# Partial-sum tiles of the seven-product (Strassen-Winograd) input projections: running sums kept in the tiles that hold the first product

A Trainium2 kernel in Tile, reviewed for correctness before it was run.

## The reference

~~~python
import jax, jax.numpy as jnp
from jax import lax
import numpy as np
D_MODEL = 1024
BATCH = 1
SEQ = 1024
DEPTH = 1
A_HEADS = 16
A_KV_HEADS = 2
A_HEAD_DIM = 64
A_GROUP = A_HEADS // A_KV_HEADS
A_WIDTH = A_HEADS * A_HEAD_DIM
A_KV_WIDTH = A_KV_HEADS * A_HEAD_DIM
WINDOW = 128
BLOCK = 128
ROPE_THETA = 10000.0
B_HEADS = 4
B_QK_WIDTH = D_MODEL // 2
B_V_WIDTH = D_MODEL
B_KEY_DIM = B_QK_WIDTH // B_HEADS
B_VAL_DIM = B_V_WIDTH // B_HEADS
GATE_RANK = 16
GATE_TAU = 16.0
CHUNK = 64
EPS = 1e-5
NEG_INF = -1e30
IN_SPLITS = (A_WIDTH, A_KV_WIDTH, A_KV_WIDTH, A_WIDTH,
             B_QK_WIDTH, B_QK_WIDTH, B_V_WIDTH, B_V_WIDTH,
             GATE_RANK,
             D_MODEL, D_MODEL)
IN_WIDTH = (2 * A_WIDTH + 2 * A_KV_WIDTH + 2 * B_QK_WIDTH + 2 * B_V_WIDTH
            + GATE_RANK + 2 * D_MODEL)
kernel_name = 'hybrid_swa_sink_gla_gated_block'
def rms_norm(x, w):
    xf = x.astype(jnp.float32)
    y = xf * lax.rsqrt(jnp.mean(xf * xf, axis=-1, keepdims=True) + EPS)
    return (y * w.astype(jnp.float32)).astype(x.dtype)
def rope(x, positions):
    half = A_HEAD_DIM // 2
    inv_freq = ROPE_THETA ** (-jnp.arange(half, dtype=jnp.float32) / half)
    ang = positions.astype(jnp.float32)[..., None] * inv_freq
    cos = jnp.cos(ang)[:, :, None, :]
    sin = jnp.sin(ang)[:, :, None, :]
    xf = x.astype(jnp.float32)
    x1, x2 = xf[..., :half], xf[..., half:]
    return jnp.concatenate([x1 * cos - x2 * sin, x2 * cos + x1 * sin], axis=-1).astype(x.dtype)
def sliding_window_attention(q, k, v, sinks):
    bsz, t = q.shape[0], q.shape[1]
    nb = t // BLOCK
    qb = q.reshape(bsz, nb, BLOCK, A_KV_HEADS, A_GROUP, A_HEAD_DIM)
    kb = k.reshape(bsz, nb, BLOCK, A_KV_HEADS, A_HEAD_DIM)
    vb = v.reshape(bsz, nb, BLOCK, A_KV_HEADS, A_HEAD_DIM)
    pad = ((0, 0), (1, 0), (0, 0), (0, 0), (0, 0))
    keys = jnp.concatenate([jnp.pad(kb, pad)[:, :-1], kb], axis=2)
    vals = jnp.concatenate([jnp.pad(vb, pad)[:, :-1], vb], axis=2)
    s = jnp.einsum('bnqhgd,bnkhd->bnhgqk', qb, keys).astype(jnp.float32) * (A_HEAD_DIM ** -0.5)
    qi = jnp.arange(BLOCK)[:, None]
    ki = jnp.arange(2 * BLOCK)[None, :]
    rel = qi + BLOCK - ki
    band = (rel >= 0) & (rel < WINDOW)
    blk = jnp.arange(nb)[:, None, None]
    valid = band[None] & ((blk > 0) | (ki >= BLOCK)[None])
    s = jnp.where(valid[None, :, None, None], s, NEG_INF)
    sink = jnp.broadcast_to(
        sinks.astype(jnp.float32).reshape(A_KV_HEADS, A_GROUP)[None, None, :, :, None, None],
        s.shape[:-1] + (1,))
    p = jax.nn.softmax(jnp.concatenate([s, sink], axis=-1), axis=-1)[..., :-1]
    o = jnp.einsum('bnhgqk,bnkhd->bnqhgd', p.astype(v.dtype), vals)
    return o.reshape(bsz, t, A_WIDTH)
def gated_linear_attention(q, k, v, log_a):
    bsz, t = q.shape[0], q.shape[1]
    n = t // CHUNK
    def chunks(a):
        return a.astype(jnp.float32).reshape(bsz, n, CHUNK, B_HEADS, -1).transpose(0, 1, 3, 2, 4)
    qc = chunks(q) * (B_KEY_DIM ** -0.5)
    kc, vc = chunks(k), chunks(v)
    b = jnp.cumsum(chunks(log_a), axis=3)
    b_last = b[:, :, :, -1:, :]
    q_e = qc * jnp.exp(b)
    k_e = kc * jnp.exp(-b)
    k_s = kc * jnp.exp(b_last - b)
    causal = jnp.tril(jnp.ones((CHUNK, CHUNK), dtype=bool))
    att = jnp.where(causal, jnp.einsum('bnhid,bnhjd->bnhij', q_e, k_e), 0.0)
    o_intra = jnp.einsum('bnhij,bnhjv->bnhiv', att, vc)
    inc = jnp.einsum('bnhjd,bnhjv->bnhdv', k_s, vc)
    decay = jnp.exp(b_last[:, :, :, 0, :])
    def step(state, inp):
        dec, dS = inp
        return dec[..., None] * state + dS, state
    s0 = jnp.zeros((bsz, B_HEADS, B_KEY_DIM, B_VAL_DIM), jnp.float32)
    _, states = lax.scan(step, s0, (decay.transpose(1, 0, 2, 3), inc.transpose(1, 0, 2, 3, 4)))
    states = states.transpose(1, 0, 2, 3, 4)
    o = o_intra + jnp.einsum('bnhid,bnhdv->bnhiv', q_e, states)
    return o.transpose(0, 1, 3, 2, 4).reshape(bsz, t, B_HEADS, B_VAL_DIM)
def setup_inputs(seed: int = 0) -> dict:
    key = jax.random.key(seed)
    ks = jax.random.split(key, 13)
    f32 = jnp.float32
    def lin(k, shape, fan_in):
        return jax.random.normal(k, shape, f32) * (fan_in ** -0.5)
    x = jax.random.normal(ks[0], (BATCH, SEQ, D_MODEL), f32)
    positions = jnp.broadcast_to(jnp.arange(SEQ, dtype=jnp.int32)[None, :], (BATCH, SEQ))
    norm_w = 1.0 + 0.02 * jax.random.normal(ks[1], (DEPTH, D_MODEL), f32)
    w_in = lin(ks[2], (DEPTH, D_MODEL, IN_WIDTH), D_MODEL)
    a_sinks = 0.5 * jax.random.normal(ks[3], (DEPTH, A_HEADS), f32)
    b_gate_up = lin(ks[4], (DEPTH, GATE_RANK, B_QK_WIDTH), GATE_RANK)
    b_gate_bias = 0.1 * jax.random.normal(ks[5], (DEPTH, B_QK_WIDTH), f32)
    b_out_norm_w = 1.0 + 0.02 * jax.random.normal(ks[6], (DEPTH, B_VAL_DIM), f32)
    w_a_proj = lin(ks[7], (DEPTH, A_WIDTH, D_MODEL), A_WIDTH)
    w_b_proj = lin(ks[8], (DEPTH, B_V_WIDTH, D_MODEL), B_V_WIDTH)
    w_out = lin(ks[9], (DEPTH, D_MODEL, D_MODEL), D_MODEL)
    final_norm_w = 1.0 + 0.02 * jax.random.normal(ks[10], (D_MODEL,), f32)
    return {'x': x, 'positions': positions, 'norm_w': norm_w, 'w_in': w_in,
            'a_sinks': a_sinks, 'b_gate_up': b_gate_up, 'b_gate_bias': b_gate_bias,
            'b_out_norm_w': b_out_norm_w, 'w_a_proj': w_a_proj, 'w_b_proj': w_b_proj,
            'w_out': w_out, 'final_norm_w': final_norm_w}
def reference(x, positions, norm_w, w_in, a_sinks, b_gate_up, b_gate_bias,
              b_out_norm_w, w_a_proj, w_b_proj, w_out, final_norm_w):
    bsz, t = x.shape[0], x.shape[1]
    offsets = [int(o) for o in np.cumsum(IN_SPLITS)[:-1]]
    for layer in range(DEPTH):
        h = rms_norm(x, norm_w[layer])
        proj = jnp.einsum('btd,de->bte', h, w_in[layer])
        (a_q, a_k, a_v, a_gate, b_q, b_k, b_v, b_gate, b_low,
         m_a, m_b) = jnp.split(proj, offsets, axis=-1)
        q = rope(a_q.reshape(bsz, t, A_HEADS, A_HEAD_DIM), positions)
        k = rope(a_k.reshape(bsz, t, A_KV_HEADS, A_HEAD_DIM), positions)
        v = a_v.reshape(bsz, t, A_KV_HEADS, A_HEAD_DIM)
        o_a = sliding_window_attention(q, k, v, a_sinks[layer]) * jax.nn.silu(a_gate)
        y_a = jnp.einsum('bte,ed->btd', o_a, w_a_proj[layer])
        gk = jnp.einsum('btr,re->bte', b_low, b_gate_up[layer]) + b_gate_bias[layer]
        log_a = jax.nn.log_sigmoid(gk.astype(jnp.float32)) / GATE_TAU
        o_b = gated_linear_attention(b_q.reshape(bsz, t, B_HEADS, B_KEY_DIM),
                                     b_k.reshape(bsz, t, B_HEADS, B_KEY_DIM),
                                     b_v.reshape(bsz, t, B_HEADS, B_VAL_DIM),
                                     log_a.reshape(bsz, t, B_HEADS, B_KEY_DIM))
        o_b = rms_norm(o_b.astype(x.dtype), b_out_norm_w[layer]).reshape(bsz, t, B_V_WIDTH)
        o_b = o_b * jax.nn.silu(b_gate)
        y_b = jnp.einsum('bte,ed->btd', o_b, w_b_proj[layer])
        merged = jax.nn.sigmoid(m_a) * y_a + jax.nn.sigmoid(m_b) * y_b
        x = x + jnp.einsum('btd,de->bte', merged, w_out[layer])
    return rms_norm(x, final_norm_w)
_drawn_inputs = setup_inputs
def setup_inputs(seed=0):
    import zlib
    import numpy as np
    out = dict(_drawn_inputs(seed))
    spreads = {}
    factors = {'norm_w': 4.05,
     'a_sinks': 64.0,
     'b_gate_bias': 4.073,
     'b_out_norm_w': 24.323,
     'final_norm_w': 8.497}
    for name, (base, spread) in spreads.items():
        noise = np.random.default_rng([zlib.crc32(name.encode()), seed]).standard_normal(out[name].shape)
        drawn = base * np.exp(spread * noise) if base else spread * noise
        out[name] = __import__('jax').numpy.asarray(drawn.astype(out[name].dtype))
    for name, factor in factors.items():
        out[name] = (out[name] * factor).astype(out[name].dtype)
    return out
~~~

## The kernel before

This version deadlocked:

~~~text
DeadlockException: Deadlock detected!
Tile wr_3878 (needed by I-3879, InstDMACopy from kernel.py::87) is waiting for a slot of tag 'wr' (without tag= or offset=, a tile's tag is its name) of pool 'wraw' (bufs=2); all of that tag's slots are held by wr_3686, wr_3785.
Tile u1_3019 (needed by I-3021, InstTensorTensor from kernel.py::373) is waiting for a slot of tag 'u1' (without tag= or offset=, a tile's tag is its name) of pool 'up_' (bufs=2); all of that tag's slots are held by u1_2847, u1_2848.
Tile sj_3151 (needed by I-3153, InstMatmult from kernel.py::332) is waiting for a slot of tag 'sj' (without tag= or offset=, a tile's tag is its name) of pool 'ps_sj' (bufs=6); all of that tag's slots are held by sj_2965, sj_2966, sj_3023, sj_3024, sj_3087, sj_3088.
Tile wh_3223 (needed by I-3225, InstTensorCopy from kernel.py::83) is waiting for a slot of tag 'wh' (without tag= or offset=, a tile's tag is its name) of pool 'wpart' (bufs=3); all of that tag's slots are held by wh_3137, wh_3215, wh_3219.
If the tiles on a line above must be live at the same time, raise bufs= for their tag or give some of them another tag.
  line 942, in kernel: with tile.TileContext(nc, **_TC) as tc:
~~~

Parts that the change does not touch are left out, as marked.

~~~python
from contextlib import ExitStack, contextmanager, nullcontext
import numpy as np
import concourse.bass as bass
import concourse.tile as tile
from concourse import mybir
from concourse._compat import with_exitstack
F32 = mybir.dt.float32
F32R = mybir.dt.float32r
I32 = mybir.dt.int32
AF = mybir.ActivationFunctionType
ALU = mybir.AluOpType
PSUM = bass.MemoryType.PSUM
DRAM = bass.MemoryType.DRAM
P = 128
T = 1024
D = 1024
NT = T // P
KT = D // P
TH = T // 512
EPS = 1e-5
NEG = -1e30
AH, AKV, AD = 16, 2, 64
BH, BK, BV = 4, 128, 256
RANK = 16
O_AQ, O_AK, O_AV, O_AG = 0, 1024, 1152, 1280
O_BQ, O_BK, O_BV, O_BG = 2304, 2816, 3328, 4352
O_LOW, O_MA, O_MB = 5376, 5392, 6416
C_ID, C_FREQ, C_LE, C_UP = 0, 128, 129, 257
C_KEEP, C_COLS = 257, 385
MAGIC = 12582912.0
def _constants():
# ... lines 32 to 37 left out
    c[:, C_FREQ] = freq[r % 32]
    return c
def _turn_parts(k):
    from fractions import Fraction
# ... lines 42 to 44 left out
    hi = Fraction(round(f * 4096), 4096)
    return float(hi), float(f - hi)
@with_exitstack
def layer_kernel(ctx: ExitStack, tc: tile.TileContext, consts, x, positions, norm_w, w_in, a_sinks,
                 b_gate_up, b_gate_bias, b_out_norm_w, w_a_proj, w_b_proj, w_out, final_norm_w, out):
    nc = tc.nc
    def pool_of(**kw):
        return tc.tile_pool(reuse_waits="tile", **kw)
# ... lines 53 to 66 left out
    def bank(tag):
        return psum[tag].tile([P, 512], F32, tag=tag, name=tag)
    psum["pj"] = pj
    sp_cum = spill.tile([BH * BK, T], F32, name="sp_cum")
    sp_oa = spill.tile([D, T], F32, name="sp_oa")
    sp_ob = spill.tile([D, T], F32, name="sp_ob")
    sp_ma = spill.tile([D, T], F32, name="sp_ma")
    sp_mb = spill.tile([D, T], F32, name="sp_mb")
    sp_bq = spill.tile([BH * BK, T], F32, name="sp_bq")
    sp_bk = spill.tile([BH * BK, T], F32, name="sp_bk")
    sp_bv = spill.tile([T, BH * BV], F32, name="sp_bv")
    sp_bg = spill.tile([BH * BV, T], F32, name="sp_bg")
    sp_t1 = spill.tile([D, T], F32, name="sp_t1")
    sp_rope = spill.tile([3, 32, T], F32, name="sp_rope")
# ... lines 81 to 84 left out
    def wtile(w, col):
        raw = wraw.tile([P, KT, P], F32, name="wr")
        nc.sync.dma_start(raw, w[:, col : col + P].rearrange("(k p) c -> p k c", p=P))
        h, l = (wpart.tile([P, KT * P], F32R, name=f"w{y}").rearrange("p (k c) -> p k c", k=KT) for y in "hl")
        split_w(raw, h, l)
        return [(h[:, 4 * i : 4 * i + 4, :], l[:, 4 * i : 4 * i + 4, :]) for i in range(2)]
    pace = []
    def half_product(p, w, m, start, stop):
# ... lines 93 to 97 left out
    def proj(w, m):
        p = bank("pj")
        for i in range(2):
            half_product(p, w[i], m[i], i == 0, i == 1)
        return p
    def rstd_of(pool, ss, n, width):
        r = pool.tile([P, width], F32, name="rstd")
        nc.gpsimd.tensor_scalar(r, ss, 1.0 / n, EPS, ALU.mult, ALU.add)
        nc.gpsimd.tensor_tensor(r, r, mhalf[:, :width], ALU.pow)
        return r
    big = ctx.enter_context(pool_of(name="big", bufs=1, side="right"))
    hctx = ExitStack()
    def slot(pool, tag, dt=F32R):
        return pool.tile([P, 4, 512], dt, tag=tag, name=tag)
    def halves():
        return [[[slot(big, f"o{4 * j + 2 * i + y}") for y in range(2)] for i in range(2)] for j in range(TH)]
    hT = halves()
    mwork = hctx.enter_context(pool_of(name="mwork", bufs=2, side="right"))
    gctx = ExitStack()
    rt = gctx.enter_context(pool_of(name="rt", bufs=1, side="right"))
    cst = const.tile([P, C_KEEP], F32, name="cst")
    ident = cst[:, C_ID : C_ID + P]
    le = cst[:, C_LE : C_LE + P]
    mhalf = const.tile([P, 8], F32, name="mhalf")
# ... lines 122 to 124 left out
    with ExitStack() as cx:
        xp = cx.enter_context(pool_of(name="xp", bufs=3, side="right"))
        xp1 = cx.enter_context(pool_of(name="xp1", bufs=1, side="right"))
        nwb = xp1.tile([P, D], F32, name="nwb")
        xts = [xp1.tile([P, D], F32, name=f"xt{t}") for t in range(NT)]
# ... lines 130 to 139 left out
        def token_tile(t):
            xt = xts[t]
            junk = xp.tile([P, D], F32, name="junk", bufs=1)
            ss = xp.tile([P, 1], F32, name="ss")
# ... lines 144 to 155 left out
        def m_half(c, w, th, tag="pj"):
# ... lines 157 to 159 left out
            m = mwork.tile([P, 512], F32, name="gt")
# ... lines 161 to 169 left out
                m_half(t - 4, w_first[t - 4], 0)
            token_tile(t)
    lp = gctx.enter_context(pool_of(name="lp", bufs=1, side="right"))
    rctx = ExitStack()
    rp = rctx.enter_context(pool_of(name="rp", bufs=1, side="right"))
    sctx = ExitStack()
    tp = sctx.enter_context(pool_of(name="tp", bufs=1))
    sr = sctx.enter_context(pool_of(name="sr", bufs=4))
    t1, t2, t3, t4 = ([tp.tile([P, 4, 512], F32R, name=f"t{i}{y}") for y in "hl"] for i in range(1, 5))
    b11, b21 = hT[0]
    b12, b22 = hT[1]
    def f(m, y, k):
        return m[y][:, k, :].bitcast(F32)
    def t_sums():
        with pool_of(name="tb", bufs=2) as tb:
            for k in range(4):
                def t_split(m, r):
                    nc.scalar.copy(m[0][:, k, :], r)
                    nc.vector.tensor_sub(m[1][:, k, :], r, f(m, 0, k))
                def difference(m, a, b):
                    r = tb.tile([P, 512], F32, name="tr")
                    r2 = tb.tile([P, 512], F32, name="tr2")
                    nc.vector.tensor_sub(r, f(a, 0, k), f(b, 0, k))
                    nc.vector.tensor_sub(r2, f(a, 1, k), f(b, 1, k))
                    nc.vector.tensor_add(r, r, r2)
                    t_split(m, r)
                    return r
                def less(m, a, r):
                    nc.vector.tensor_sub(r, f(a, 0, k), r)
                    nc.vector.tensor_add(r, r, f(a, 1, k))
                    t_split(m, r)
                r = difference(t1, b12, b11)
                less(t2, b22, r)
                less(t4, b21, r)
                difference(t3, b22, b12)
    nc.sync.dma_start(cst[:, P:], consts[:, P:C_KEEP])
    upf = rp.tile([P, P], F32, name="upf")
    nc.sync.dma_start(upf, consts[:, C_UP:])
    sinks = const.tile([P, AH], F32, name="sinks")
    nc.sync.dma_start(sinks, a_sinks.to_broadcast([P, AH]))
    pos = rt.tile([P, 256], I32, name="pos")
    for g in range(4):
        nc.sync.dma_start(pos[g * 32 : g * 32 + 32, :], positions[:, g * 256 : g * 256 + 256].to_broadcast([32, 256]))
    lwr = rp.tile([P, KT, RANK], F32, name="lwr")
    nc.sync.dma_start(lwr, w_in[:, O_LOW : O_LOW + RANK].rearrange("(k p) c -> p k c", p=P))
    lw = rp.tile([P, KT, P], F32R, name="lw")
    nc.vector.memset(lw[:, :, 2 * RANK :].bitcast(F32), 0.0)
    nc.vector.tensor_copy(lw[:, :, :RANK], lwr)
    nc.vector.tensor_sub(lw[:, :, RANK : 2 * RANK], lwr, lw[:, :, :RANK].bitcast(F32))
    gur = rp.tile([P, BH * BK], F32, name="gur")
    for g in range(8):
        nc.sync.dma_start(gur[g * 16 : g * 16 + 16, :], b_gate_up[0])
    gu = lp.tile([P, BH * BK], F32R, name="gu")
    gut = rp.tile([P, BH * BK], F32R, name="gut")
    nc.vector.tensor_copy(gut, gur)
    nc.vector.tensor_copy(gu[0:64, :], gut[0:64, :].bitcast(F32))
    nc.vector.tensor_sub(gu[64:128, :], gur[64:128, :], gut[64:128, :].bitcast(F32))
    gbias = lp.tile([P, BH], F32, name="gbias")
    nc.sync.dma_start(gbias, b_gate_bias[0].rearrange("(h e) -> e h", h=BH))
    bnw = lp.tile([P, 2], F32, name="bnw")
    nc.sync.dma_start(bnw, b_out_norm_w[0].rearrange("(v p) -> p v", p=P))
    nc.vector.tensor_scalar_mul(bnw, bnw, 0.25 * BK**-0.5)
    run = lp.tile([P, 512], F32, name="run")
    nc.gpsimd.memset(run, 1.0)
    nc.gpsimd.memset(run[:, ::P], 0.0)
    def m_tiles(cs, w=None):
        w = w or [wtile(w_in, O_MA + c * P) for c in cs]
        for th in range(TH):
            for c, wc in zip(cs, w):
                p = proj(wc, hT[th])
                m = mwork.tile([P, 512], F32, name="gt")
                nc.scalar.activation(m, p, AF.Tanh, scale=0.5)
                nc.sync.dma_start(sp_ma[c * P : (c + 1) * P, th * 512 : th * 512 + 512], m)
    fillers = list(range(4, 8))
    def silu2(pool, name, w, th, bufs=None):
        p = proj(w, hT[th])
        t = mwork.tile([P, 512], F32, name="gt")
        nc.scalar.activation(t, p, AF.Tanh, scale=0.5)
        g = pool.tile([P, 512], F32, name=name, bufs=bufs)
        nc.vector.scalar_tensor_tensor(g, t, 1.0, p, ALU.add, ALU.mult)
        return g
    for c in range(3):
        m_half(c, w_first[c], 1)
    t_sums()
    low = lp.tile([P, T], F32R, name="low")
    for th in range(TH):
        sl = slice(th * 512, th * 512 + 512)
        p = bank("av")
        for k in range(KT):
            for y in range(2):
                nc.tensor.matmul(p, lw[:, k, :], hT[th][k // 4][y][:, k % 4, :], start=k == 0 and y == 0,
                                 stop=k == KT - 1 and y == 1)
        for o in (0, 64):
            nc.scalar.copy(low[o : o + 32, sl], p[0:32, :])
            nc.vector.tensor_sub(low[o + 32 : o + 64, sl], p[0:32, :], low[0:32, sl].bitcast(F32))
    caus = const.tile([P, P], I32, name="caus")
    nc.vector.tensor_copy(caus, le)
    up = const.tile([P, 2, P], I32, name="up")
    for h in range(2):
        nc.vector.tensor_copy(up[:, h, :], upf)
    cend = const.tile([P, BH, 2 * NT], F32, name="cend")
    neg = const.tile([P, 1], F32, name="neg")
    nc.vector.memset(neg, NEG)
    m_tiles([3])
    rctx.close()
    c1.close()
    def rotary_tables():
        ang = rt.tile([P, 256], F32, name="ang")
        nc.vector.tensor_copy(ang, pos)
        nc.vector.tensor_scalar_mul(ang, ang, cst[:, C_FREQ : C_FREQ + 1])
        digits = []
        for i, k in enumerate((22, 11, 0)):
            d = rt.tile([P, 256], F32, name=f"dig{i}")
            nc.vector.tensor_scalar(d, ang, 2.0**-k, MAGIC, ALU.mult, ALU.add)
            nc.vector.tensor_scalar(d, d, MAGIC, None, ALU.subtract)
            nc.vector.scalar_tensor_tensor(ang, d, -(2.0**k), ang, ALU.mult, ALU.add)
            digits.append((d, *_turn_parts(k)))
        turns = rt.tile([P, 256], F32, name="turns")
        rnd = rt.tile([P, 256], F32, name="rnd")
        def reduce_turns():
            nc.vector.tensor_scalar(rnd, turns, MAGIC, None, ALU.add)
            nc.vector.tensor_scalar(rnd, rnd, MAGIC, None, ALU.subtract)
            nc.vector.tensor_sub(turns, turns, rnd)
        nc.vector.tensor_scalar_mul(turns, digits[0][0], digits[0][1])
        for d, hi, lo in digits[1:]:
            nc.vector.scalar_tensor_tensor(turns, d, hi, turns, ALU.mult, ALU.add)
        reduce_turns()
        for d, hi, lo in digits:
            nc.vector.scalar_tensor_tensor(turns, d, lo, turns, ALU.mult, ALU.add)
        hi0, lo0 = _turn_parts(0)
        nc.vector.scalar_tensor_tensor(turns, ang, hi0 + lo0, turns, ALU.mult, ALU.add)
        trig = [rt.tile([P, 256], F32, name=f"trig{i}") for i in range(3)]
        two_pi = float(np.float32(2 * np.pi))
        pi_lo = float(np.nextafter(np.float32(np.pi), np.float32(0)))
        for i in range(2):
            if i == 1:
                nc.vector.tensor_scalar(turns, turns, 0.25, None, ALU.add)
            reduce_turns()
            a = rt.tile([P, 256], F32, name="rad")
            nc.vector.tensor_scalar(a, turns, two_pi, pi_lo, ALU.mult, ALU.min)
            nc.vector.tensor_scalar(a, a, -pi_lo, None, ALU.max)
            nc.scalar.activation(trig[i], a, AF.Sin)
        nc.vector.tensor_scalar_mul(trig[2], trig[0], -1.0)
        for i in range(3):
            for g in range(4):
                nc.sync.dma_start(sp_rope[i, :, g * 256 : g * 256 + 256], trig[i][g * 32 : g * 32 + 32, :])
    slots = []
    def part(raw, n):
        if n == 256:
            slots.clear()
            h, l = (wpart.tile([P, KT * P], F32R, name=f"w{y}") for y in "hl")
        else:
            if not slots:
                two = [wpart.tile([P, KT * P], F32R, name=f"w{y}") for y in "hl"]
                slots.extend([[y[:, i * 512 : i * 512 + 512] for y in two] for i in (1, 0)])
            h, l = slots.pop()
        h, l = (y.rearrange("p (k c) -> p k c", k=4) for y in (h, l))
        split_w(raw, h, l)
        return h, l
    def token_product(p, w, m, t, start, stop):
        for k in range(4):
            for y, (i, j) in enumerate(((0, 0), (1, 0), (0, 1))):
                nc.tensor.matmul(p, m[i][:, k, t * P : t * P + P], w[j][:, k, :], start=start and k == 0 and y == 0, skip_group_check=True,
                                 stop=stop and k == 3 and y == 2)
    def seven_products(raw, tset, n, u_pool, dest, emit, order=None, early=None, fine=False, after=None):
        (a11, a21), (a12, a22) = raw
        b11, b21, t4, t2, t3, t1, b22 = tset
        nb = n // P
        w = {i: part(r, n) for i, r in ((1, a11), (2, a12), (6, a22))}
        nc.vector.tensor_add(a22, a21, a22)
        nc.vector.tensor_sub(a21, a11, a21)
        nc.vector.tensor_sub(a11, a22, a11)
        nc.vector.tensor_sub(a12, a12, a11)
        by = {1: (b11, a11), 2: (b21, a12), 3: (t2, a11), 4: (t1, a22), 5: (t3, a21), 6: (t4, a22), 7: (b22, a12)}
        x, u = {}, {}
        def like(p, o):
            return p.rearrange("p (t c) -> p t c", t=2) if len(o.shape) == 3 else p
        def product(i, b):
            if n == P:
                half_product(x[i][b], w[i], by[i][0], not order or i not in (3, 5, 7), not order or i not in (1, 3, 4))
            else:
                for t in range(2):
                    token_product(x[i][b][:, t * 256 : t * 256 + 256], w[i], by[i][0], 2 * b + t,
                                  t == 0 and (not order or i not in (3, 5, 7)),
                                  t == 1 and (not order or i not in (1, 3, 4)))
        def give(a, th, i, j):
            for b in range(nb):
                o = dest(a, th, b)
                nc.vector.tensor_add(o, like(u[i][b], o), like(x[j][b], o))
                emit(o, a, th, b)
        def ahead(i):
            if i not in w:
                w[i] = part(by[i][1], n)
        def alone(i, following=None):
            ahead(i)
            x[i] = [bank("sj") for b in range(nb)]
            for b in range(nb):
                product(i, b)
            if following:
                ahead(following)
        def total(name, i, j):
            o = [u_pool.tile([P, 512], F32, name=name) for b in range(nb)]
            for b in range(nb):
                nc.vector.tensor_add(o[b], u[i][b], x[j][b])
            return o
        def copied(name, i):
            o = [u_pool.tile([P, 512], F32, name=name) for b in range(nb)]
            for b in range(nb):
                nc.scalar.copy(o[b], x[i][b])
            return o
        if not order:
            alone(1)
            u[1] = copied("u1", 1)
            alone(2, 3)
            give(0, 0, 1, 2)
            alone(6)
            u[6] = copied("u6", 6)
            alone(3, 5)
            u[3] = total("u1", 1, 3)
            alone(5, 4)
            u[5] = total("u3", 3, 5)
            for b in range(nb):
                o = dest(1, 0, b)
                nc.vector.tensor_add(o, like(u[6][b], o), like(u[5][b], o))
                emit(o, 1, 0, b)
            alone(4, 7)
            u[4] = total("u1", 3, 4)
            give(1, 1, 5, 4)
            alone(7)
            give(0, 1, 4, 7)
            return
        for i in order:
            ahead(i)
            x[i] = x[{3: 1, 5: 1, 7: 4}[i]] if i in (3, 5, 7) else [bank("sj") for b in range(nb)]
            if i == 7 and fine:
                break
            for b in range(nb):
                product(i, b)
            if i in (1, 3, 5):
                u[i] = [u_pool.tile([P, 512], F32, name=f"u{i}") for b in range(nb)]
                for b in range(nb):
                    nc.scalar.copy(u[i][b], x[i][b])
                    if i == 3 and early:
                        early(u[i][b], 0, 1, b)
            if i == 2:
                give(0, 0, 1, 2)
            if i in (4, 5) and 4 in x and 5 in u:
                give(1, 1, 5, 4)
            if i in (5, 6) and 6 in x and 5 in u:
                give(1, 0, 5, 6)
            if i == 7:
                give(0, 1, 3, 7)
            if after:
                after(i)
        if fine:
            for b in range(nb):
                o = dest(0, 1, b)
                for t in range(2):
                    c = slice(t * 256, t * 256 + 256)
                    token_product(x[7][b][:, c], w[7], b22, 2 * b + t, False, t == 1)
                    nc.vector.tensor_add(o[:, t, :], u[3][b][:, c], x[7][b][:, c])
                    emit(o, 0, 1, b, (t,))
    sctx.enter_context(banks(sj=6))
    up_ = sctx.enter_context(pool_of(name="up_", bufs=2))
    def log_gate(hd, th):
        p = bank("pj")
        sl = slice(th * 512, th * 512 + 512)
        nc.tensor.matmul(p, gu[:, hd * BK : hd * BK + BK], low[:, sl], start=True, stop=True)
        gx = up_.tile([P, 512], F32, name="u3")
        ge = up_.tile([P, 512], F32, name="u1")
        bias = gbias[:, hd : hd + 1]
        nc.scalar.activation(ge, p, AF.Abs, bias=bias)
        nc.vector.tensor_scalar(gx, p, bias, 0.0, ALU.add, ALU.min)
        nc.scalar.activation(ge, ge, AF.Exp, scale=-1.0)
        nc.scalar.activation(ge, ge, AF.Ln, bias=1.0)
        nc.vector.tensor_sub(gx, gx, ge)
        nc.vector.tensor_tensor_scan(ge, run, gx, 0.0, ALU.mult, ALU.add)
        ends = cend[:, hd, th * 8 : th * 8 + 8]
        nc.vector.tensor_copy(ends, ge[:, 63::64])
        nc.vector.tensor_sub(gx.rearrange("p (n t) -> p n t", n=4), ge.rearrange("p (n t) -> p n t", n=4),
                             ends[:, ::2].rearrange("p (n t) -> p n t", t=1).to_broadcast([P, 4, P]))
        nc.sync.dma_start(sp_cum[hd * BK : hd * BK + BK, sl], gx)
    def pair(col, n, emit):
        raw = []
        for i in range(2):
            rows = w_in[i * 512 : i * 512 + 512, :]
            if n == P:
                r = sr.tile([P, 4, 256], F32, name="sraw")
                nc.sync.dma_start(r, rows[:, col : col + 256].rearrange("(k p) c -> p k c", p=P))
                raw.append([r[:, :, :P], r[:, :, P:]])
            else:
                raw.append([sr.tile([P, 4, 256], F32, name="sraw") for a in range(2)])
                for a in range(2):
                    c = col + a * n
                    nc.sync.dma_start(raw[i][a], rows[:, c : c + n].rearrange("(k p) c -> p k c", p=P))
        seven_products(raw, (b11, b21, t4, t2, t3, t1, b22), n, up_,
                       lambda a, th, b: up_.tile([P, 512], F32, name="c"), emit)
    def keep(sp, row, mode=None):
        def emit(c, a, th, b):
            if mode == "tanh":
                nc.scalar.activation(c, c, AF.Tanh, scale=0.5)
            elif mode == "silu":
                t = mwork.tile([P, 512], F32, name="gt")
                nc.scalar.activation(t, c, AF.Tanh, scale=0.5)
                nc.vector.scalar_tensor_tensor(c, t, 1.0, c, ALU.add, ALU.mult)
                nc.gpsimd.tensor_scalar_mul(c, c, bnw[:, a : a + 1])
            elif mode in ("up", "down"):
                t = mwork.tile([P, 512], F32, name="gt")
                r = row + a * P
                nc.sync.dma_start(t, sp_cum[r : r + P, th * 512 : th * 512 + 512])
                nc.scalar.activation(t, t, AF.Exp, scale=1.0 / 16.0 if mode == "up" else -1.0 / 16.0)
                nc.gpsimd.tensor_mul(c, c, t)
            if mode == "token":
                t = th * 512 + b * 256
                nc.sync.dma_start(sp[t : t + 256, row + a * BV : row + a * BV + BV].rearrange("(t p) c -> p t c", p=P),
                                  c.rearrange("p (t c) -> p t c", t=2))
            else:
                nc.sync.dma_start(sp[row + a * P : row + a * P + P, th * 512 : th * 512 + 512], c)
        return emit
    for c in range(0, 8, 2):
        pair(O_MB + c * P, P, keep(sp_mb, c * P, "tanh"))
        for th in range(TH):
            log_gate(c // 2, th)
        if c == 2:
            rotary_tables()
    for c in range(0, BH, 2):
        pair(O_BQ + c * P, P, keep(sp_bq, c * P, "up"))
        pair(O_BK + c * P, P, keep(sp_bk, c * P, "down"))
    for c in range(0, 8, 2):
        pair(O_BG + c * P, P, keep(sp_bg, c * P, "silu"))
    for c in range(0, BH, 2):
        pair(O_BV + c * BV, BV, keep(sp_bv, c * BV, "token"))
    sctx.close()
    gctx.close()
    with ExitStack() as c2:
        c2.enter_context(banks(sc=3, pt=1, av=2))
        ap0 = c2.enter_context(pool_of(name="ap0", bufs=1))
        aps = c2.enter_context(pool_of(name="aps", bufs=1))
        ap1 = c2.enter_context(pool_of(name="ap1", bufs=1))
        ap = c2.enter_context(pool_of(name="ap", bufs=3))
        cos = ap0.tile([P, T], F32, name="cos")
        sin = ap0.tile([P, T], F32, name="sin")
        for g in range(4):
            nc.sync.dma_start(cos[g * 32 : g * 32 + 32, :], sp_rope[1])
            nc.sync.dma_start(sin[g * 32 : g * 32 + 32, :], sp_rope[0 if g % 2 else 2])
        def rope(w, th):
            sl = slice(th * 512, th * 512 + 512)
            p = proj(w, hT[th])
            q = ap0.tile([P, 512], F32, name="q", bufs=2)
            nc.scalar.copy(q, p)
            qs = ap0.tile([P, 512], F32, name="qs", bufs=2)
            for g in range(4):
                o = (g ^ 1) * 32
                nc.sync.dma_start(qs[g * 32 : g * 32 + 32, :], q[o : o + 32, :])
            nc.gpsimd.tensor_mul(qs, qs, sin[:, sl])
            nc.gpsimd.tensor_mul(q, q, cos[:, sl])
            nc.gpsimd.tensor_add(q, q, qs)
            return q
        kk = [[(aps if g else ap0).tile([P, NT + 1, P], F32R, name=f"k{g}{x}") for x in "hl"] for g in range(AKV)]
        for g in range(AKV):
            for y in range(2):
                nc.gpsimd.memset(kk[g][y][:, NT, :].bitcast(F32), 0.0)
        w = wtile(w_in, O_AK)
        for th in range(TH):
            r = rope(w, th).rearrange("p (n t) -> p n t", n=4)[:, ::-1, :]
            sl = slice(NT - 4 - th * 4, NT - th * 4)
            for g in range(AKV):
                o = g * 64
                for o2 in (o, 64 - o):
                    nc.scalar.activation(kk[g][0][o2 : o2 + 64, sl, :], r[o : o + 64], AF.Copy, scale=AD**-0.5)
                for o2 in (o, 64 - o):
                    nc.vector.scalar_tensor_tensor(kk[g][1][o2 : o2 + 64, sl, :], r[o : o + 64], AD**-0.5,
                                                   kk[g][0][o : o + 64, sl, :].bitcast(F32), ALU.mult, ALU.subtract)
        vv = ap1.tile([P, NT, AKV, 2 * AD], F32R, name="vv")
        dv = ap1.tile([P, NT, AKV, 2 * AD], F32R, name="dv")
        vctx = ExitStack()
        vpool = vctx.enter_context(pool_of(name="vpool", bufs=1, side="right"))
        vfs = vpool.tile([P, NT + 1, AKV, AD], F32, name="vfs")
        nc.gpsimd.memset(vfs[:, 0], 0.0)
        w = wtile(w_in, O_AV)
        for th in range(TH):
            p = proj(w, hT[th])
            vt = ap0.tile([P, 512], F32, name="q", bufs=2)
            nc.scalar.copy(vt, p)
            p2 = bank("pt")
            for n in range(4):
                nc.tensor.transpose(p2[:, n * P : (n + 1) * P], vt[:, n * P : (n + 1) * P], ident)
            pv = p2.rearrange("p (n g d) -> p n g d", n=4, g=AKV)
            vs = vv[:, th * 4 : th * 4 + 4]
            vf = vfs[:, th * 4 + 1 : th * 4 + 5]
            nc.vector.tensor_copy(vf, pv)
            for g in range(AKV):
                nc.scalar.copy(vs[:, :, g, :AD], vf[:, :, g, :])
                nc.gpsimd.tensor_sub(vs[:, :, g, AD:], vf[:, :, g, :], vs[:, :, g, :AD].bitcast(F32))
            dd = ap0.tile([P, 4, AKV, AD], F32, name="qs", bufs=2)
            nc.gpsimd.tensor_sub(dd, vf, vfs[:, th * 4 : th * 4 + 4])
            ds = dv[:, th * 4 : th * 4 + 4]
            for g in range(AKV):
                nc.scalar.copy(ds[:, :, g, :AD], dd[:, :, g, :])
                nc.gpsimd.tensor_sub(ds[:, :, g, AD:], dd[:, :, g, :], ds[:, :, g, :AD].bitcast(F32))
        vctx.close()
        def q_half(w, th):
            r = rope(w, th)
            qa = aps.tile([P, 512], F32R, name="qa", bufs=3)
            qb = aps.tile([P, 512], F32R, name="qb", bufs=3)
            nc.scalar.copy(qa[0:64, :], r[0:64, :])
            nc.scalar.copy(qb[64:128, :], r[64:128, :])
            nc.vector.tensor_sub(qa[64:128, :], r[0:64, :], qa[0:64, :].bitcast(F32))
            nc.vector.tensor_sub(qb[0:64, :], r[64:128, :], qb[64:128, :].bitcast(F32))
            return qa, qb
        def attend(i, th, qs, ag):
            kv = i // 4
            h0 = 2 * i
            oa = ap.tile([P, 512], F32, name="oa", bufs=2)
            for u in range(2):
                nm = ap.tile([P, 4], F32, name="nm")
                den = ap.tile([P, 4], F32, name="den")
                sm = ap.tile([P, 4, P + 1], F32, name="sm", bufs=2)
                sel = []
                for b in range(2):
                    n = th * 4 + u * 2 + b
                    k0 = NT - 1 - n
                    s = bank("sc")
                    for h in range(2):
                        lq = qs[h][:, (u * 2 + b) * P : (u * 2 + b + 1) * P]
                        for x in range(2):
                            nc.tensor.matmul(s[:, h * 256 : h * 256 + 256], lq,
# ... lines 597 to 617 left out
                parts = [ap.tile([P, 4, P], F32R, name=nm_, bufs=2) for nm_ in ("ph", "pl", "ch", "cl")]
# ... lines 619 to 632 left out
                fo = ap.tile([P, 256], F32, name="fo", bufs=2)
# ... lines 634 to 642 left out
        def prep(i):
            w = wtile(w_in, O_AQ + i * P)
            q = [q_half(w, th) for th in range(TH)]
            w = wtile(w_in, O_AG + i * P)
            return q, [silu2(ap, "ag", w, th, bufs=3) for th in range(TH)]
        nxt = prep(0)
        for i in range(KT):
# ... lines 650 to 661 left out
    def split(pool, name, x, width, copy, sub, bufs=None):
        h, l = (pool.tile([P, width], F32R, name=name + y, bufs=bufs) for y in "hl")
        copy(h, x)
        sub(l, x, h.bitcast(F32))
        return h, l
    def three(p, a, b, start, stop):
        for y, (i, j) in enumerate(((0, 0), (0, 1), (1, 0))):
            nc.tensor.matmul(p, a[i], b[j], start=start and y == 0, stop=stop and y == 2)
    att_buf = [bp1.tile([P, P], F32, name=f"att{i}") for i in range(4)]
    for a in att_buf:
        nc.gpsimd.memset(a, 0.0)
    def half_bank(tag):
        return bank(tag)[:, :256]
    cend_ = cend.rearrange("p h (n e) -> p h n e", e=2)
    dec = [bp1.tile([P, BH, NT], F32, name=f"dec{i}") for i in range(3)]
# ... lines 677 to 679 left out
    def gla_loads(hd, th):
        sl = slice(th * 512, th * 512 + 512)
        ks, vs = slice(hd * BK, (hd + 1) * BK), slice(hd * BV, (hd + 1) * BV)
        qT = hpa.tile([P, 512], F32, name="bq")
        kT = hpa.tile([P, 512], F32, name="bk")
        nc.sync.dma_start(qT, sp_bq[ks, sl])
        nc.sync.dma_start(kT, sp_bk[ks, sl])
        kp = hpa.tile([P, 512], F32, name="kp")
        nc.gpsimd.tensor_mul(kp.rearrange("p (n t) -> p n t", n=4), kT.rearrange("p (n t) -> p n t", n=4),
                             dec[2][:, hd, th * 4 : th * 4 + 4].rearrange("p (n t) -> p n t", t=1).to_broadcast([P, 4, P]))
        bg = hp.tile([P, 2, 512], F32, name="bg")
        nc.sync.dma_start(bg, sp_bg[vs, sl].rearrange("(v p) t -> p v t", p=P))
        return qT, kT, kp, split(bpe, "q", qT, 512, nc.vector.tensor_copy, nc.vector.tensor_sub), bg
    state = [None] * BH
    steps = []
    def gla_step(hd, t, qT, kT, kp, q_, bg):
# ... lines 696 to 706 left out
        vr = hpv.tile([P, BV], F32, name="vr")
# ... lines 708 to 710 left out
        S = state[hd]
        three(o, split(bps, "at", at, P, nc.scalar.copy, nc.vector.tensor_sub), v_, True, t == 0)
        if t:
            mid, end = (d[:, hd, t : t + 1] for d in dec[:2])
            Sh, Sl = (bps.tile([P, BV], F32R, name=y) for y in ("Sh", "Sl"))
# ... lines 716 to 718 left out
        if t < NT - 1:
            si = half_bank("sc")
            three(si, ktok, v_, True, True)
            S2 = bp.tile([P, BV], F32, name=f"S{hd % 2}", bufs=2)
# ... lines 723 to 727 left out
        ss = bp.tile([P, 1], F32, name="bss")
        on = bp.tile([P, BV], F32, name="on")
# ... lines 730 to 757 left out
    with pool_of(name="raws", bufs=3, side="right") as raws:
        for th in range(TH):
            for k in range(KT):
                raw = raws.tile([P, 512], F32, name="oraw")
# ... lines 762 to 768 left out
    def ya(c, th, w):
        sl = slice(th * 512, th * 512 + 512)
        m = yw.tile([P, 512], F32, name="ym")
        nc.sync.dma_start(m, sp_ma[c * P : (c + 1) * P, sl])
        p = proj(w, oa[th])
        t1 = yw.tile([P, 512], F32, name="yt")
# ... lines 775 to 778 left out
    def block(y):
        return [slot(bs, f"b{2 * y + x}") if y < 5 else slot(big, f"o{2 * y + x - 10}") for x in range(2)]
    def split_block(m, k, r):
        nc.scalar.copy(m[0][:, k, :], r)
# ... lines 783 to 794 left out
    def raw_block(k, i, th):
        r = rp.tile([P, 512], F32, name="r")
        row = (4 * i + k) * P
        nc.sync.dma_start(r, sp_ob[row : row + P, th * 512 : th * 512 + 512])
        return r
    ob = [block(y) for y in range(5)]
    for k in range(4):
# ... lines 802 to 805 left out
        t2 = rp.tile([P, 512], F32, name="r")
# ... lines 807 to 825 left out
    def raw_tile():
        ring[0] += 1
        return (wraw, wraw, sr, sr)[(ring[0] - 1) % 4].tile([P, KT, P], F32, name="wr")
# ... lines 829 to 831 left out
    def sums(i):
        y = {1: 0, 2: 1, 3: 3, 4: 5, 5: 4, 6: 2, 7: 6}[i]
        mt[y] = block(y)
        def diff(k):
            t2s.append(rp.tile([P, 512], F32, name="r"))
# ... lines 837 to 860 left out
    for k in range(4):
# ... lines 862 to 867 left out
        def merge(o, a, th, b):
            c = (4 * a + k) * P
            m = yw.tile([P, 512], F32, name="ym")
            t = yw.tile([P, 512], F32, name="yt")
# ... lines 872 to 881 left out
    fnw = zw.tile([P, D], F32, name="fnw", bufs=1)
    ssq = zw.tile([P, NT, 4], F32, name="ssq", bufs=1)
    nc.sync.dma_start(fnw, final_norm_w[None, :].to_broadcast([P, D]))
    def finish(t, cs, zc):
        ss = zw.tile([P, 1], F32, name="zs")
# ... lines 887 to 895 left out
    for h in range(2):
# ... lines 897 to 901 left out
        def residual(u, a, th, b):
            xr = zw.tile([P, 2, 256], F32, name="xr")
# ... lines 904 to 909 left out
        def norm(o, a, th, b, ts=(0, 1)):
# ... lines 911 to 913 left out
            for t in ts:
                tok = th * 4 + b * 2 + t
                junk = zw.tile([P, 256], F32, name="zj", bufs=1)
# ... lines 917 to 925 left out
_INS = ["x", "positions", "norm_w", "w_in", "a_sinks", "b_gate_up", "b_gate_bias", "b_out_norm_w",
        "w_a_proj", "w_b_proj", "w_out", "final_norm_w"]
_TC = dict(schedule_with_timeline_sim=True)
_OUTS = [((1, T, D), "float32")]
def kernel(**inputs):
# ... lines 931 to 934 left out
    for name in ["consts"] + _INS:
        a = _constants() if name == "consts" else np.ascontiguousarray(inputs[name])
        arrays[f"in_{name}_dram"] = a
        args.append(nc.dram_tensor(f"in_{name}_dram", a.shape, mybir.dt.from_np(a.dtype), kind="ExternalInput").ap())
    for i, (shape, dtype) in enumerate(_OUTS):
        dt = mybir.dt.from_np(np.dtype(dtype))
        args.append(nc.dram_tensor(f"out_{i}_dram", shape, dt, kind="ExternalOutput").ap())
    with tile.TileContext(nc, **_TC) as tc:
        layer_kernel(tc, *args)
    r = _run(nc, [arrays], core_ids=[0])
    return r.results[0]["out_0_dram"]
~~~

## The change

The seven-product routine builds its four output blocks from running sums P1, P1+P3, P1+P3+P5 and P1+P3+P4. The previous build stopped because the running sum P1+P3 took fresh `u1` tiles while the old ones, holding P1, still held both slots. The change lets `total` write into a tile list it is given, so the `u1` tiles are updated in place from P1 to P1+P3 and then to P1+P3+P4. Only the sum that must live beside them, `u[5]`, takes new tiles, under `u3`.

~~~diff
--- before.py
+++ after.py
@@ -366,15 +366,16 @@
             for b in range(nb):
                 product(i, b)
             if following:
                 ahead(following)
-        def total(name, i, j):
-            o = [u_pool.tile([P, 512], F32, name=name) for b in range(nb)]
+        def total(o, i, j):
             for b in range(nb):
                 nc.vector.tensor_add(o[b], u[i][b], x[j][b])
             return o
+        def tiles(name):
+            return [u_pool.tile([P, 512], F32, name=name) for b in range(nb)]
         def copied(name, i):
-            o = [u_pool.tile([P, 512], F32, name=name) for b in range(nb)]
+            o = tiles(name)
             for b in range(nb):
                 nc.scalar.copy(o[b], x[i][b])
             return o
         if not order:
@@ -384,17 +385,17 @@
             give(0, 0, 1, 2)
             alone(6)
             u[6] = copied("u6", 6)
             alone(3, 5)
-            u[3] = total("u1", 1, 3)
+            u[3] = total(u[1], 1, 3)
             alone(5, 4)
-            u[5] = total("u3", 3, 5)
+            u[5] = total(tiles("u3"), 3, 5)
             for b in range(nb):
                 o = dest(1, 0, b)
                 nc.vector.tensor_add(o, like(u[6][b], o), like(u[5][b], o))
                 emit(o, 1, 0, b)
             alone(4, 7)
-            u[4] = total("u1", 3, 4)
+            u[4] = total(u[3], 3, 4)
             give(1, 1, 5, 4)
             alone(7)
             give(0, 1, 4, 7)
             return
~~~

## The check

The check is the build for the chip, then a run in the instruction-level simulator with its race detector on. The run must end, and the outputs must be finite and agree with the reference within bounds. The ways it can end:

A. it passes
B. a data race: two accesses to the same memory (SBUF, PSUM or DRAM) that nothing orders, a PSUM bank conflict among them
C. a semaphore race: a wait that different increments can meet, or an increment or clear that is not ordered with a wait and can change what the wait sees
D. deadlock or hang: instructions wait on each other for ever, whether the build finds the cycle, the simulator stops, or the run times out
E. NaN or inf turns up in an output or on the way
F. wrong values: finite, but they differ from the reference by more than the check allows
G. a read of memory that was never written or still holds another tile's data, or an access out of bounds
H. the build refuses the kernel: no space, an operand or instruction that the hardware rules do not allow, or a check of the builder such as low-precision accumulation
I. the chip stops the program with an error

## The review, before the run

**Slots of `u1` (the reported deadlock).** For the `O_BV` pairs `n` is 256, so `nb` is 2 and `copied("u1", 1)` fills both slots of `up_` (bufs=2). The old `total("u1", 1, 3)` wanted a third slot that only its own add could free. Now `u[3] = total(u[1], 1, 3)` and `u[4] = total(u[3], 3, 4)` take none. The next pair's `u1` copies wait for `give(0, 1, 4, 7)`, which needs nothing from that pair.

**The other three waits in the message.** By their numbers, `sj_2965/2966`, `3023/3024` and `3087/3088` are products 3, 5 and 4, and `sj_3151` is product 7. It waited for product 3's banks, which that add frees. `wh_3223` waited on product 7 (`wh_3137`) and on the next pair's parts. `wr_3878` waited behind those in turn. All four hang from one root.

**Remaining slots at `nb` = 2.**
- `sj` has 6 banks and each product takes 2. Product 3 reuses 1's banks after the scalar copies, 5 reuses 2's after `give(0, 0, 1, 2)`, 4 reuses 6's after the `u6` copies, and 7 reuses 3's after the in-place add.
- `u6` and `u3` need 2 of 2 slots. Their earlier holders, the `O_BG` pairs, release them without depending on this pair.
- `c` needs one slot at a time and frees it on its store.
- `wh`/`wl` (3 slots) are written in the order 1, 2, 6, 3, 5, 4, 7, the order of the products.
- `sraw` uses 4 of 4. The next pair's loads wait for parts 3, 5, 4 and 7, which need nothing from that pair.
- At `n` = 128 one `u1` tile per pair remains, so `log_gate`, which shares `u1` and `u3`, has more room than before.

**Lifetime of overwritten values.** P1's last other reader is `give(0, 0, 1, 2)`, before the first overwrite. P1+P3 is last read by `total(tiles("u3"), 3, 5)`, before the second. `u[5]` has its own tiles, and `give(1, 1, 5, 4)` reads `u[5]` and `x[4]`, not the alias. `u[1]`, `u[3]` and `u[4]` are one list, and no later line wants an older value. The copies run on ScalarE and the adds on VectorE; Tile orders them through the tiles.

**Algebra.** `less(t4, b21, r)` gives b21−T2, so product 6 enters with a plus. The blocks come out as P1+P2, P1+P3+P5+P6, P1+P3+P5+P4 and P1+P3+P4+P7, which is Winograd's form for S1 to S4 as built in `a22, a11, a21, a12`. In `w`, parts 1, 2 and 6 are split before those in-place updates.

**PSUM.** `token_product` sets start only for `t == 0`, so one start covers both 256-column halves of a bank. The Trainium skill's PSUM page says that start clears the whole bank's written bits, so the second half's first matmul overwrites. Each product stands alone in its bank here. The in-place add has one PSUM input and one SBUF input.

**Layout and dtype.** Block `b`, half `t` is token tile `2b+t`. The token store's `(t p) c -> p t c` matches it. The sums stay F32, and an exact in-place add is already used in `t_sums`.

**Space.** Tags and sizes are unchanged. `up_` holds four tags of 2 × 2 KiB, about what `tb` and `rp` took in the same gap earlier.

**Least trusted.** The attention, GLA and merge phases come after the point where the last schedule stopped. Some of their lines are not shown, and their slots (`qa` bufs=3, `ag` bufs=3, the `order` path) have not been proved by that build. Another deadlock there is the likeliest failure.

Chances: A 0.70, B 0.02, C 0.02, D 0.12, E 0.01, F 0.05, G 0.02, H 0.05, I 0.01.

Forecast: A

## The result

The version passed the check. It also gave the right result on a Trainium2 chip.

## Why

**Why the earlier build stopped.** The report's numbers can be counted out against the code. In the `not order` path with `nb` = 2, old `total("u1", 1, 3)` makes tiles 3019 and 3020 and then adds I-3021 and I-3022. `alone(5, 4)` follows with `sj_3023` and `sj_3024`. Its 48 matmuls run from 3025 to 3072, and part 4 takes 3073 to 3076. The `u3` sum takes 3077 to 3080, block (1, 0) takes 3081 to 3086, and product 4 starts at `sj_3087`. The same count puts part 7 at `wh_3137`, product 7 at `sj_3151` and the next pair's parts 1, 2 and 6 at `wh_3215`, `wh_3219` and `wh_3223`. A second `n` = 256 pair follows, so the stuck one is the `O_BV` pair with `c` = 0.

**The root wait.** In code order the holders come first: `u1_2847` and `u1_2848` are the copies made by `copied("u1", 1)`. The waiter comes later: `u1_3019`, the output of I-3021. That add reads `u[1][0]`, so the holder's slot cannot be freed until the waiter has run, and `up_` has `bufs=2`. At `n` = 128 `nb` is 1, so the second slot could take the sum, and the report shows no wait there.

**The other three lines hung from it.**
- `sj_3151` comes after products 3, 5 and 4. Product 3's banks are freed by the blocked adds; 5 and 4 are read by later sums.
- `wh_3223` comes after part 7, which product 7 reads, and after the next pair's parts 1 and 2.
- `wr_3878` is a later weight tile; its place behind the `wh` queue is inferred, not counted.

The change touches only the tiles used by the sums, not `wr`, `sj` or `wh`, and the whole build then completed. That decides that none of the three had a separate root.

**Why the new form has no such wait.** `u[3] = total(u[1], 1, 3)` and `u[4] = total(u[3], 3, 4)` write tiles that already have their slots. Of the running sums only `tiles("u3")` needs new ones, two of two.

**Why the numbers stay right.** Each value is overwritten after its last reader other than the overwriting add itself:
- P1 is read by `give(0, 0, 1, 2)`, which stands before the first overwrite.
- P1+P3 is read by `u[5] = total(tiles("u3"), 3, 5)`, which stands before the second.
- `give(1, 1, 5, 4)` reads `u[5]` and `x[4]`, neither of them the reused tiles.

Tile orders these accesses through the tiles' history. Each in-place add has the same tile as output and first input and one PSUM operand.

**Small slips that would break it (not run).** Writing `u[5]` over `u[3]` as well would make block (1, 1) P1+P3+P5+2·P4 and put P5 into block (0, 1). Moving `give(0, 0, 1, 2)` below the first `total` would put P3 into block (0, 0). Both would be finite wrong values.

**Not settled.** The pass does not show how near the outputs came to the bounds, whether more `bufs` would have served, or what the in-place form costs in overlap.

## On a chip

The check counts a PSUM bank conflict as a race, so its pass means that it found none. The Trainium skill's PSUM page says that the silicon does not arbitrate when two engines touch one bank and quadrant at once, and that this ends in an error and often wrong data. The reported Trainium2 run gave the right result, so no wrong data of that kind showed in it; other runs are not covered.

## The review in hindsight

The forecast was right. The deciding step was "The old `total("u1", 1, 3)` wanted a third slot that only its own add could free", joined to the finding that the new calls "take none". Tracing the other three waits back to that root kept the four-line message from being read as four faults, and the pass bears this out. The lifetime check, reader by reader, closed the new risk that in-place sums bring.

Two steps were thinner. The report's numbers were matched to products without writing out the count, though 48 matmuls per product make it exact. `wr_3878` was placed "behind those in turn" with no argument. Neither changed the result. The doubt kept for the later phases was fair, since the failed build had not proved their slots.

## What to carry to other kernels

When a deadlock report names several tags, place each waiter and holder in code order and look for an instruction whose output needs a slot that its own input holds until that instruction has run; the other lines may hang from it. Count slots at the largest trip: a ring of two in which each step writes new tiles from those of the step before serves one tile per step, but fails when each step takes two. When the cure is to update in place, list every reader of the old value and check that each stands before the overwrite, and give any sum that must live beside it its own tile.
